# Transformer block with sparse attention, pooling, gated linear attention and output projection

A Trainium2 kernel in raw Bass, and a series of changes to it. Each change is traced through the code, then its result is given.

The kernel splits gain-scaled fp32 activations and fp32 weights into high and low parts, projects them on PE with three products per block, and spills part of the results to DRAM for later stages. Its attention part runs 48 steps, six heads of eight row tiles: PE forms the logits, DVE adds the mask and takes the row maximum, ACT takes the exponential, PE transposes the probabilities, and `pv` multiplies them with `v` into `bank[6]`. Pool normalises the query and key data of one head pair at a time in `norm_qk` and splits it per head into `qk_st` with `split_qk`, while SP loads the inputs of later stages. The output projection multiplies the mixed result by `w_out` and adds `x`. Each engine has its own instruction stream, and counted semaphores such as `qk_split`, `turned`, `pv_kept` and `wo_ready` order reads and writes between them.

## The inputs

The reference program's inputs, by name, type and shape:

~~~text
x: float32 [1, 1024, 1024]
norm_g: float32 [1, 1024]
w_in: float32 [1, 1024, 3540]
att_q_gain: float32 [1, 64]
att_k_gain: float32 [1, 64]
pool_w: float32 [1, 4, 64, 64]
pool_scale: float32 [1, 256]
gla_w_gate: float32 [1, 16, 192]
gla_b_gate: float32 [1, 192]
gla_out_gain: float32 [1, 96]
w_out: float32 [1, 1024, 1024]
~~~

## The kernel

This version passes the check below. Parts that the changes do not touch are left out, as marked.

~~~python
from contextlib import ExitStack
import numpy as np
import concourse.bass as bass
from concourse import mybir
F32 = mybir.dt.float32
F32R = mybir.dt.float32r
BF16 = mybir.dt.bfloat16
U32 = mybir.dt.uint32
I32 = mybir.dt.int32
U8 = mybir.dt.uint8
ALU = mybir.AluOpType
ACT = mybir.ActivationFunctionType
AX = mybir.AxisListType
P = 128
S = 1024
D = 1024
T = S // P
K = D // P
EPS = 1e-6
HEADS, HD = 6, 64
PAIRS = HEADS // 2
IH, IDIM = 4, 64
TOPK = 256
T0 = TOPK // P
TS = T - T0
GH, GK, GV, RANK = 4, 48, 96, 16
GP = 64
TAU = 16.0
CH = 64
WB = 384
NEG = -3.0e38
NEGM = -1.0e30
IDXW = IH * IDIM + IDIM + IH + RANK
C0 = IDXW
CW = 3 * WB
A0 = C0 + CW
AW = 4 * WB
B0 = A0 + AW
BW = 512
WCOLS = B0 + 2 * WB
BLOCK_AT = [0] + [C0 + WB * i for i in range(3)] + [A0 + WB * i for i in range(6)]
BLOCK_W = [IDXW] + [WB] * 8 + [BW - WB]
NBLK = len(BLOCK_W)
NC_UNITS = 3 * T
MOFF = [P * t * (t + 1) // 2 for t in range(T + 1)]
SOFF = [MOFF[t] - MOFF[T0] for t in range(T + 1)]
PADL = 16
CI, CC, CTI, CTS, CON, CCH, CNT, CW1 = 0, 128, 256, 384, 512, 640, 642, 674
CONSTS = 676
class Chain:
    def __init__(self, engine, sem, after_loop_wait=None):
        self.engine, self.sem, self.n, self.off = engine, sem, 0, 0
        self.after_loop_wait = after_loop_wait
    def step(self, ins):
        ins.then_inc(self.sem, 1)
        self.n += 1
    def wait(self):
        self.engine.wait_ge(self.sem, self.off + self.n)
        if self.after_loop_wait and not isinstance(self.off, int):
            self.after_loop_wait(self.engine)
    def link(self, ins):
        self.step(ins)
        self.wait()
    def loop(self, i, stride):
        self.off, self.began, self.stride = i * stride, self.n, stride
    def end(self, rounds):
        assert self.n - self.began == self.stride, (self.n - self.began, self.stride)
        self.off = 0
        self.n += self.stride * (rounds - 1)
def program(nc, d):
    ctx = ExitStack()
    with ctx:
        def sb(name, shape, dt=F32):
            return ctx.enter_context(nc.sbuf_tensor(name, shape, dt))
        def sem(name):
            return ctx.enter_context(nc.semaphore(name))
# ... lines 77 to 116 left out
        def place(items):
            with ExitStack() as layer:
                at = 0
                for name, shape, dt, first in sorted(items, key=lambda x: x[3]):
                    assert first >= at, (name, first, at)
                    if first > at:
                        layer.enter_context(nc.sbuf_tensor(f"gap_{name}", [P, first - at], U8))
                    placed[name] = layer.enter_context(nc.sbuf_tensor(name, shape, dt))
                    size = int(np.prod(shape[1:])) * {F32: 4, F32R: 4, BF16: 2, U8: 1}[dt]
                    at = first + (size + 31) // 32 * 32
                    placed.setdefault("top", 0)
                    placed["top"] = max(placed["top"], at)
        SC, RL, EV, GL = 124 * kib, 141 * kib, 150 * kib, 156 * kib
# ... lines 130 to 179 left out
        whole = ctx.enter_context(nc.sbuf_tensor("region", [P, v_["top"]], U8))
        del whole
        pA = ctx.enter_context(nc.psum_tensor("pA", [P, 2, 512], F32))
        pB = ctx.enter_context(nc.psum_tensor("pB", [P, 2, 512], F32))
        p4, p5, p6, p7 = (ctx.enter_context(nc.psum_tensor(f"p{i}", [P, 512], F32)) for i in range(4, 8))
        bank = [pA[:, 0, :], pA[:, 1, :], pB[:, 0, :], pB[:, 1, :], p4[:, :], p5[:, :], p6[:, :], p7[:, :]]
        proj_c = nc.dram_tensor("proj_c", [S, CW], F32).ap()
        proj_a = nc.dram_tensor("proj_a", [S, AW], F32).ap()
        mix_d = nc.dram_tensor("mix_d", [K - PAIRS, P, S], F32).ap()
# ... lines 189 to 207 left out
        nl_done, scaled_done, state_done, masked_done, y_done = (
            sem(n) for n in ("nl_done", "scaled_done", "state_done", "masked_done", "y_done"))
        kv_kept, y_out, gla_clear = sem("kv_kept"), sem("y_out"), sem("gla_clear")
        rdiag_ready, rstdB_made, rstdB_ready = sem("rdiag_ready"), sem("rstdB_made"), sem("rstdB_ready")
        wpd_clear, wpd_in = sem("wpd_clear"), sem("wpd_in")
        pf_made, pf_kept, silu_done = sem("pf_made"), sem("pf_kept"), sem("silu_done")
        pooled_done, yb_made, yb_done, yb_out = sem("pooled_done"), sem("yb_made"), sem("yb_done"), sem("yb_out")
        qk_in, v_in, z_in = sem("qk_in"), sem("v_in"), sem("z_in")
        qk_squared, qk_summed, qk_split = sem("qk_squared"), sem("qk_summed"), sem("qk_split")
        qk_normed = sem("qk_normed")
        turned, kept_act, kept_dve, swapped = sem("turned"), sem("kept_act"), sem("kept_dve"), [sem(f"swapped{i}") for i in range(2)]
        logits_made, logits_read, max_ready, prob_done = (
            sem(n) for n in ("logits_made", "logits_read", "max_ready", "prob_done"))
        pv_made, pv_kept, gate_silu, gate_done, mixA_done = (
            sem(n) for n in ("pv_made", "pv_kept", "gate_silu", "gate_done", "mixA_done"))
        passed = sem("passed")
        wo_in = [sem(f"wo_in{i}") for i in range(4)]
        wo_ready = sem("wo_ready")
        mix_in = sem("mix_in")
# ... lines 227 to 231 left out
        SMALL = 8 * 16
        NU = NC_UNITS + 4 * T
        NDOT = TS * IH
        NBK = NU // 4 * 16
        OUT_ORDER = [3, 4, 5, 6, 7, 0, 1, 2]
        OUT_TILES = [0, 1, 2, 3, 6, 4, 5, 7]
        YB_BANK = [1, 3, 6, 7]
        def flat(ap):
            return ap.rearrange("p a n -> p (a n)")
        def tiles(t0, n=1):
            return slice(t0 * P, (t0 + n) * P)
        def idx_kept_after(t):
            return t + 1 if t < T0 else T0 + 2 * (t + 1 - T0)
        def groups(t):
            return [range(a, min(a + 4, t + 1)) for a in range(0, t + 1, 4)]
        STEPS = HEADS * T
        QK_ROUND = 10
        head_group, prob_group, gate_group, plan = {}, {}, {}, []
        group_no = 0
        for i in range(-1, STEPS + 4):
            todo = []
            if i == -1:
                todo += [("head", (0, n)) for n in range(4)]
            elif i // T + 1 < HEADS and 3 <= i % T < 7:
                todo.append(("head", (i // T + 1, i % T - 3)))
            if i > 3 and (i - 3) % (2 * T) == 0:
# ... lines 258 to 268 left out
        def wait_kept(engine, no):
            engine.wait_ge(kept_act if by_act[no] else kept_dve, sum(a == by_act[no] for a in by_act[:no + 1]))
        def group_bank(no):
            return bank[(4, 5, 7)[no % 3]]
        def last_prob_group(s):
            return max(no for (step, _), no in prob_group.items() if step == s)
        def alone(engine):
            engine.sem_inc(passed, 1)
        @block.sync
        def _(sp):
            def load_w(n_at, width, k):
                return sp.dma_start(w_raw[:, k, 0:width], d["w"][k * P:(k + 1) * P, n_at:n_at + width])
# ... lines 281 to 290 left out
            for t in range(T):
# ... lines 292 to 294 left out
                sp.wait_ge(w_ready, t + 1)
                load_w(BLOCK_AT[1], WB, t).then_inc(w_in[t], 16)
            for k in range(K):
                sp.wait_ge(w_ready, K + k + 1)
                load_w(BLOCK_AT[2], WB, k).then_inc(w_in[k], 16)
            for n in range(1, 4):
                for t in range(T):
                    u = (n - 1) * T + t
                    sp.wait_ge(proj_kept, u + 1)
                    sp.dma_start(proj_c[tiles(t), (n - 1) * WB:n * WB], evac[:, u % 4, :]).then_inc(spilled[u % 4], 16)
                    sp.wait_ge(w_ready, K * (n + 1) + t + 1)
                    load_w(BLOCK_AT[n + 2], WB, t).then_inc(w_in[t], 16)
            for i in range(4):
                sp.wait_ge(spilled[i], NC_UNITS // 4 * 16)
            with sp.Fori(0, 2) as it:
                for b in range(2):
# ... lines 311 to 314 left out
                    for t in range(T):
                        sp.wait_ge(proj_kept, it * 16 + (NC_UNITS + 8 * b + t + 1))
                        sp.dma_start(proj_a[tiles(t), bass.ds(blk * WB, WB)], evac[:, t % 4, :]).then_inc(spilled[t % 4], 16)
                        sp.wait_ge(w_ready, it * 16 + (K * (5 + b) + t + 1))
                        sp.dma_start(w_raw[:, t, :], d["w"][t * P:(t + 1) * P, bass.ds(blk * WB + (A0 + 2 * WB), WB)]).then_inc(w_in[t], 16)
                        if t >= 6:
                            j = t - 6
                            sp.wait_ge(y_kept, it * 4 + (2 * b + j) + 2)
                            sp.dma_start(mix_d[2:5, :, bass.ds((blk * 2 + j) * P, P)].rearrange("c p n -> p c n"),
                                         yT[:, :, :]).then_inc(y_out, 16)
            for i in range(4):
                sp.wait_ge(spilled[i], NBK)
            sp.wait_ge(y_kept, T + 1)
            for w in range(2):
                sp.dma_start(raw_qk[:, w, :, :], proj_a[:, w * WB:w * WB + P].rearrange("(t p) n -> p t n", p=P)).then_inc(qk_in, 16)
            sp.wait_ge(wpd_clear, 1)
            for grp in range(4):
                o = HD * (grp % 2)
                sp.dma_start(wpd[o:o + HD, grp // 2, o:o + HD], d["pool_w"][grp]).then_inc(wpd_in, 16)
            def load_qk(p):
                for w in range(2):
                    sp.dma_start(raw_qk[:, w, :, :], proj_a[:, w * WB + p * P:w * WB + p * P + P].rearrange("(t p) n -> p t n", p=P)).then_inc(qk_in, 16)
            sp.wait_ge(qk_normed, 1)
            load_qk(1)
            sp.wait_ge(pf_made, 6)
            sp.wait_ge(w_ready, NBLK * K)
            sp.dma_start(gate[:, :, :], proj_a[:, 3 * WB:4 * WB].rearrange("(t p) n -> p t n", p=P)).then_inc(z_in, 16)
            def load_wo(n):
                k, half = n % K, n // K
                if n >= 4:
                    sp.wait_ge(wo_ready, n - 3)
                sp.dma_start(wo_raw[:, n % 4, :], d["w_out"][OUT_ORDER[k] * P:(OUT_ORDER[k] + 1) * P,
                                                            512 * half:512 * half + 512]).then_inc(wo_in[n % 4], 16)
            def swap(h):
                for half in range(2):
                    wait_kept(sp, head_group[h, 1 + 2 * half])
                    cols = slice(512 * half, 512 * half + 512)
                    for a, b in ((0, HD), (HD, 0)):
                        sp.dma_start(kT[a:a + HD, h % 2, 1, cols].bitcast(F32), kT[b:b + HD, h % 2, 0, cols].bitcast(F32)).then_inc(swapped[half], 16)
            swap(0)
            sp.wait_ge(pf_made, 8)
            sp.dma_start(v[:, :, :], proj_a[:, 2 * WB:3 * WB].rearrange("(t p) n -> p t n", p=P)).then_inc(v_in, 16)
            for n in range(4):
                load_wo(n)
            for u in range(4):
                sp.wait_ge(yb_done, u + 1)
                sp.dma_start(mix_d[u // 2, :, 512 * (u % 2):512 * (u % 2) + 512], zT[:, u // 2, 512 * (u % 2):512 * (u % 2) + 512]).then_inc(yb_out, 16)
            swap(1)
            for n in range(4, 8):
                load_wo(n)
            sp.wait_ge(qk_normed, 2)
            load_qk(2)
            for h in range(2, HEADS):
                swap(h)
                if h == 2:
                    sp.wait_ge(yb_out, 4 * 16)
                    sp.wait_ge(y_out, (T + 1) * 16)
                    for n in range(K - PAIRS):
                        sp.dma_start(mix_raw[:, n, :], mix_d[n]).then_inc(mix_in, 16)
                if h == 3:
                    for n in range(8, 12):
                        load_wo(n)
            for n in range(12, 16):
                load_wo(n)
            sp.wait_ge(turned, group_no)
            def out_at(u):
                return (tiles(OUT_TILES[u]), slice(0, 512)) if u < T else (tiles(u - T), slice(512, 1024))
            for u in range(4):
                sp.dma_start(res[:, u, :], d["x"][out_at(u)]).then_inc(res_in[u], 16)
            for u in range(2 * T):
                sp.wait_ge(out_added, u + 1)
                sp.dma_start(d["out"][out_at(u)], outb[:, u % 4, :]).then_inc(out_out[u % 4], 16)
                if u + 4 < 2 * T:
                    sp.dma_start(res[:, u % 4, :], d["x"][out_at(u + 4)]).then_inc(res_in[u % 4], 16)
# ... lines 389 to 391 left out
        def _(pe):
            def project(out, t, buf, width, first_k=0, last_k=K, ready=None):
                for k in range(first_k, last_k):
                    if ready is not None:
                        pe.wait_ge(w_ready, ready + k + 1)
                    for n, (a, w) in enumerate(((hT_hi, w_hi), (hT_hi, w_lo), (hT_lo, w_hi))):
                        last = nc.tensor.matmul(out, a[:, k, tiles(t)], w[:, buf, k, 0:width],
                                                start=(k == 0 and n == 0), stop=(k == K - 1 and n == 2))
                return last
# ... lines 401 to 418 left out
            def dots(n):
                t, h = T0 + n // IH, n % IH
                width = (t + 1) * P
                if n >= 2:
                    pe.wait_ge(dots_relu, n - 1)
                dst = (pA, pB)[n % 2]
                for c in range(0, width, 512):
                    w = min(512, width - c)
                    for m in range(2):
                        last = nc.tensor.matmul(dst[:, c // 512, 0:w], iqT[:, h, (t - T0) * P:(t - T0 + 1) * P],
                                                ikT[:, m, c:c + w], start=(m == 0), stop=(m == 1))
                last.then_inc(dots_made, 1)
            for n in range(1, 4):
                for t in range(T):
# ... lines 433 to 436 left out
                    if u >= 2:
                        pe.wait_ge(proj_kept, u - 1)
                    project(bank[4 + u % 2][:, 0:WB], t, n % 2, WB, ready=n * K if t == 0 else None).then_inc(proj_made, 1)
            pe.wait_ge(dots_relu, NDOT)
            pe.wait_ge(gla_clear, 1)
            def gla(stage_no, i, j, rounds):
                if stage_no == 1:
                    if j == 0:
                        pe.wait_ge(y_kept, i + 1)
                    pe.wait_ge(ggs_ready, i + 1)
                    nc.tensor.transpose(bank[0][0:RANK, 0:P], ggs[:, :], ident).then_inc(ggT_made, 1)
                if stage_no == 2:
                    pe.wait_ge(ggT_kept, i + 1)
                    nc.tensor.matmul(bank[1][:, 0:GH * GK], ggT[:, :], wg[:, :], start=True, stop=True).then_inc(z_made, 1)
                if stage_no == 3:
                    pe.wait_ge(nl_done, i + 1)
# ... lines 453 to 508 left out
            with pe.Fori(0, 2) as it:
                for b in range(2):
                    for t in range(T):
                        pe.wait_ge(proj_kept, it * 16 + (NC_UNITS + 8 * b + t - 1))
                        if t == 0:
                            pe.wait_ge(w_ready, it * 16 + (K * (5 + b)))
                        project(bank[4 + t % 2][:, 0:WB], t, b, WB).then_inc(proj_made, 1)
                        if t < 7:
                            gla(t + 1, it * 4 + 2 * b, 0, it * 2 + b)
# ... lines 518 to 524 left out
            for u in range(8):
# ... lines 526 to 532 left out
                for k in range(K):
                    for n, (w, a) in enumerate(((w_hi, hT_hi), (w_hi, hT_lo), (w_lo, hT_hi))):
                        last = nc.tensor.matmul(bank[4 + u % 2], w[:, buf, k, col:col + P], a[:, k, 512 * half:512 * half + 512],
                                                start=(k == 0 and n == 0), stop=(k == K - 1 and n == 2))
                last.then_inc(pf_made, 1)
            def turn(no, kind, what):
                if no >= 3:
                    wait_kept(pe, no - 3)
                if kind == "head":
                    (h, n), w = what, what[1] % 2
                    sources = [qk_st[:, w, h % 2, 4 * (n // 2) + i, :] for i in range(4)]
                    if n == 0:
                        pe.wait_ge(qk_split, h + 1)
                elif kind == "prob":
                    sources = [prob[:, what[0] % 3, kt * P:(kt + 1) * P] for kt in what[1]]
                    pe.wait_ge(prob_done, what[0] + 1)
                else:
                    p, n = what
                    sources = [gate[:, 4 * n + i, p * P:(p + 1) * P] for i in range(4)]
                    pe.wait_ge(gate_done, p + 1)
                for n, src in enumerate(sources):
                    last = nc.tensor.transpose(group_bank(no)[:, n * P:(n + 1) * P], src, ident)
                last.then_inc(turned, 1)
            def logits(s):
                h, t = s // T, s % T
                if s >= 2:
                    pe.wait_ge(logits_read, s - 1)
                if t % 4 == 0:
                    half = t // 4
                    wait_kept(pe, head_group[h, 2 * half])
                    wait_kept(pe, head_group[h, 2 * half + 1])
                    pe.wait_ge(swapped[half], 32 * (h + 1))
                width = (t + 1) * P
                dst = (pA, pB)[s % 2]
                for c in range(0, width, 512):
                    w = min(512, width - c)
                    for m in range(2):
                        last = nc.tensor.matmul(dst[:, c // 512, 0:w], qT[:, h % 2, tiles(t)], kT[:, h % 2, m, c:c + w],
                                                start=(m == 0), stop=(m == 1))
                last.then_inc(logits_made, 1)
            def pv(s):
                h, t = s // T, s % T
                if s == 0:
                    pe.wait_ge(v_in, 16)
                if s >= 1:
                    pe.wait_ge(pv_kept, s)
                for grp in groups(t):
                    wait_kept(pe, prob_group[s, tuple(grp)])
                rows = slice(HD * (h % 2), HD * (h % 2) + HD)
                for kt in range(t + 1):
                    last = nc.tensor.matmul(bank[6][rows, 0:P], v[:, kt, HD * h:HD * h + HD],
                                            probT[:, s % 2, kt, :], start=(kt == 0), stop=(kt == t))
                last.then_inc(pv_made, 1)
            pe.wait_ge(pf_kept, 8)
            for group in plan[0]:
                turn(*group)
            pe.wait_ge(wpd_in, 4 * 16)
            for u in range(4):
                m, half = u // 2, u % 2
                pe.wait_ge(pooled_done, m + 1)
# ... lines 593 to 605 left out
            def out(t, k, w_hi_, w_lo_):
                for n, (a, w) in enumerate(((mix_hi, w_hi_), (mix_hi, w_lo_), (mix_lo, w_hi_))):
                    last = nc.tensor.matmul(bank[t], a[:, k, tiles(t)], w[:, k, :],
                                            start=(k == 0 and n == 0), stop=(k == K - 1 and n == 2))
                return last
            for k in range(K):
# ... lines 612 to 614 left out
                for t in OUT_TILES:
                    if k == 0 and t == 0:
                        pe.wait_ge(logits_read, STEPS)
                    if k == 0 and t == 6:
                        for group in plan[STEPS + 4]:
                            turn(*group)
                        pe.wait_ge(pv_kept, STEPS)
                    if k == 0 and t in (4, 5, 7):
                        for no in range(group_no - 3, group_no):
# ... lines 624 to 628 left out
            for t in range(T):
                if t == 0:
                    pe.wait_ge(wo_ready, 2 * K)
                pe.wait_ge(out_added, OUT_TILES.index(t) + 1)
                for k in range(K):
                    last = out(t, k, wo_hi2, wo_lo2)
                last.then_inc(out_made, 1)
        @block.scalar
        def _(act):
# ... lines 638 to 652 left out
            def relu(n):
                t = T0 + n // IH
                act.wait_ge(dots_made, n + 1)
                if n >= 2:
                    act.wait_ge(dots_added, n - 1)
                src = flat((pA, pB)[n % 2][:, :, :])
                nc.scalar.activation(relus[:, n % 2, 0:(t + 1) * P], src[:, 0:(t + 1) * P], ACT.Relu).then_inc(dots_relu, 1)
            def keep(u_off, u, t, func, spills):
                act.wait_ge(proj_made, u_off + (u + 1))
                if spills is not None:
                    act.wait_ge(spilled[u % 4], spills)
                nc.scalar.activation(evac[:, u % 4, :], bank[4 + u % 2][:, 0:WB], func,
                                     scale=rstd[:, t:t + 1]).then_inc(proj_kept, 1)
# ... lines 666 to 673 left out
            def turn_in(i, tile_at):
                nc.scalar.activation(ggs[:, :], gg[:, bass.ds(tile_at, 1), :].rearrange("p a n -> p (a n)"), ACT.Copy).then_inc(ggs_ready, 1)
            def gla(stage_no, i, j):
# ... lines 677 to 694 left out
                if stage_no == 4:
                    act.wait_ge(qkT_made, i + 1)
                    src = bank[3].rearrange("p (a n) -> p a n", a=4)
                    nc.scalar.activation(qkT[:, j, 0:2, :], src[:, 0:2, :], ACT.Copy, scale=float(GK) ** -0.5)
                    nc.scalar.activation(qkT[:, j, 2:4, :], src[:, 2:4, :], ACT.Copy).then_inc(qkT_kept, 1)
                    for c in range(2):
                        last = nc.scalar.activation(flat(kv[:, j, c, :, :]), bank[6 + c][:, 0:2 * GV], ACT.Copy)
# ... lines 702 to 720 left out
                if stage_no == 7:
                    act.wait_ge(y_turned, i + 1)
                    act.wait_ge(y_out, i * 16 + 16)
                    nc.scalar.activation(flat(yT[:, :, :]), bank[0][:, 0:3 * P], ACT.Copy).then_inc(y_kept, 1)
            with act.Fori(0, 2) as it:
# ... lines 726 to 742 left out
            nc.scalar.activation(rstdB[:, :], flat(pA[:, :, :]), ACT.Copy).then_inc(rstdB_ready, 1)
            def squares(p):
                act.wait_ge(qk_in, p * 32 + 32)
                for w in range(2):
                    last = nc.scalar.activation(flat(sq[:, w, :, :]), flat(raw_qk[:, w, :, :]), ACT.Square)
                last.then_inc(qk_squared, 1)
            def mix_high(k):
                c = OUT_ORDER[k]
                if c >= PAIRS:
                    act.wait_ge(mix_in, 16 * (K - PAIRS))
                if k == 1:
                    act.wait_ge(pv_made, STEPS)
                if c < PAIRS:
                    act.wait_ge(mixA_done, c + 1)
                src = mix_raw[:, k, :] if c >= PAIRS else mixA[:, c, :]
                nc.scalar.activation(mix_hi[:, k, :], src, ACT.Copy).then_inc(mixhi_ready, 1)
            squares(0)
            for u in range(4, 8):
                act.wait_ge(pf_kept, u + 1)
                z = zT[:, (u - 4) // 2, 512 * (u % 2):512 * (u % 2) + 512]
                nc.scalar.activation(z, z, ACT.Silu).then_inc(silu_done, 1)
                if u == 4:
                    act.wait_ge(qk_split, 2)
                    squares(1)
            def keep_groups(i):
                for no, kind, what in plan[i + 1]:
                    if by_act[no]:
                        act.wait_ge(turned, no + 1)
                        if kind == "head":
                            (h, n) = what
                            dst = (kT[:, h % 2, 0, :] if n % 2 else qT[:, h % 2, :])[:, 512 * (n // 2):512 * (n // 2) + 512]
                        else:
                            s, grp = what
                            dst = flat(probT[:, s % 2, grp[0]:grp[-1] + 1, :])
                            if s >= 2:
                                act.wait_ge(pv_made, s - 1)
                        nc.scalar.activation(dst, group_bank(no)[:, 0:dst.shape[-1]], ACT.Copy).then_inc(kept_act, 1)
# ... lines 780 to 782 left out
            for i in range(STEPS + 4):
                if i >= 4:
# ... lines 785 to 789 left out
                    rows = slice(HD * (h % 2), HD * (h % 2) + HD)
                    nc.scalar.activation(oT[(h // 2) % 2][rows, tiles(t)], bank[6][rows, 0:P], ACT.Copy).then_inc(pv_kept, 1)
                if i < STEPS:
                    h, t = i // T, i % T
                    act.wait_ge(max_ready, i + 1)
                    nc.scalar.activation(prob[:, i % 3, 0:(t + 1) * P], prob[:, i % 3, 0:(t + 1) * P], ACT.Exp,
                                         bias=nmx[:, i % 3:i % 3 + 1], accum_out=rsum[:, h // 2, t, h % 2:h % 2 + 1]).then_inc(prob_done, 1)
                if i < STEPS + 3:
                    keep_groups(i)
                if i == QK_ROUND:
                    act.wait_ge(qk_split, 4)
                    squares(2)
                if i == STEPS - 4:
                    mix_high(0)
            for k in range(1, K):
                mix_high(k)
        @block.vector
        def _(dve):
            own = Chain(dve, dve_done)
            link = own.link
            vec = nc.vector
            dve.wait_ge(const_in, 16)
            for k in range(K):
                dve.wait_ge(xT_in[k % 4], 16 * (k // 4 + 1))
                link(vec.tensor_scalar(hT_hi[:, k, :], xT_raw[:, k % 4, :], norm_g[:, k:k + 1], None, ALU.mult))
                vec.scalar_tensor_tensor(out=hT_lo[:, k, :], in0=xT_raw[:, k % 4, :], scalar=norm_g[:, k:k + 1],
                                         in1=hT_hi[:, k, :].bitcast(F32), op0=ALU.mult, op1=ALU.subtract).then_inc(hT_ready, 1)
            dve.sem_inc(y_done, 2)
            dve.wait_ge(rstd_ready, 1)
# ... lines 819 to 832 left out
            for n in range(NDOT):
# ... lines 834 to 837 left out
                if h == 0:
                    vec.tensor_scalar(sc, relus[:, n % 2, 0:(t + 1) * P], wgt, None, ALU.mult).then_inc(dots_added, 1)
                else:
                    dve.wait_ge(dots_added, n)
                    vec.scalar_tensor_tensor(out=sc, in0=relus[:, n % 2, 0:(t + 1) * P], scalar=wgt, in1=sc,
                                             op0=ALU.mult, op1=ALU.add).then_inc(dots_added, 1)
                if h == IH - 1:
                    dve.wait_ge(dots_added, n + 1)
                    diag = scores[:, SOFF[t] + t * P:SOFF[t + 1]]
                    own.step(vec.tensor_tensor(diag, diag, causal, ALU.add))
            own.wait()
            def count(thresholds, op, dst):
                for t in range(T0, T):
                    at = thresholds if isinstance(thresholds, float) else thresholds[:, t - T0:t - T0 + 1]
                    last = vec.tensor_scalar(out=seen[:, SOFF[t]:SOFF[t + 1]], in0=scores[:, SOFF[t]:SOFF[t + 1]], scalar1=at,
                                             scalar2=None, op0=op, op1=ALU.add, accum_out=dst[:, t - T0:t - T0 + 1])
                link(last)
# ... lines 855 to 889 left out
            def keep(u):
                dve.wait_ge(pf_made, u + 1)
                m, half = u // 2, u % 2
                cols = slice(512 * half, 512 * half + 512)
                dst = uT[:, m, PADL + 512 * half:PADL + 512 * half + 512] if m < 2 else zT[:, m - 2, cols]
                vec.tensor_tensor(dst, bank[4 + u % 2], rstdB[:, cols], ALU.mult).then_inc(pf_kept, 1)
            def add_shifted(dst, src, shift, rows):
                link(vec.tensor_tensor(dst[rows, shift:PADL + S], src[rows, shift:PADL + S], src[rows, 0:PADL + S - shift], ALU.add))
            def pool(m):
                dve.wait_ge(pf_kept, 2 * m + 2)
                a, b, u_ = win[:, 0, :], win[:, 1, :], uT[:, m, :]
                both, low, high = slice(0, P), slice(0, HD), slice(HD, P)
                add_shifted(a, u_, 1, both)
                if m == 0:
                    add_shifted(b, a, 2, high)
                else:
                    add_shifted(b, a, 2, both)
                    add_shifted(a, b, 4, both)
                    add_shifted(b, a, 8, high)
                for r, w in ((low, a), (high, b)):
                    head, rest = slice(PADL, 2 * PADL), slice(2 * PADL, PADL + S)
                    link(vec.tensor_tensor(w[r, head], w[r, head], pool_cnt[r, m, :], ALU.mult))
                    own.step(vec.tensor_tensor(u_[r, head], w[r, head], u_[r, head], ALU.subtract))
                    link(vec.scalar_tensor_tensor(out=u_[r, rest], in0=w[r, rest], scalar=pool_w1[r, m:m + 1], in1=u_[r, rest],
                                                  op0=ALU.mult, op1=ALU.subtract))
                dve.sem_inc(pooled_done, 1)
            def sums(p):
                dve.wait_ge(qk_squared, p + 1)
                vec.tensor_reduce(ssq[:, :], sq[:, :, :, :].rearrange("p w t (h n) -> p (w t h) n", h=2), axis=AX.X,
                                  op=ALU.add).then_inc(qk_summed, 1)
            keep(0)
            sums(0)
            for u in range(1, 4):
                keep(u)
            pool(0)
            for u in range(4, 6):
                keep(u)
            pool(1)
            sums(1)
            for u in range(6, 8):
                keep(u)
            def keep_groups(i):
                for no, kind, what in plan[i + 1]:
                    if by_act[no]:
                        continue
                    dve.wait_ge(turned, no + 1)
                    if kind == "gate":
                        p, n = what
                        cols = slice(512 * n, 512 * n + 512)
                        dve.wait_ge(pv_kept, (p + 1) * 2 * T)
                        vec.tensor_tensor(mixA[:, p, cols], group_bank(no), oT[p % 2][:, cols], ALU.mult).then_inc(kept_dve, 1)
                        if n == 1:
                            wait_kept(dve, no)
                            dve.sem_inc(mixA_done, 1)
                        continue
                    if kind == "head":
                        (h, n) = what
                        dst = (kT[:, h % 2, 0, :] if n % 2 else qT[:, h % 2, :])[:, 512 * (n // 2):512 * (n // 2) + 512]
                    else:
                        s, grp = what
                        dst = flat(probT[:, s % 2, grp[0]:grp[-1] + 1, :])
                        if s >= 2:
                            dve.wait_ge(pv_made, s - 1)
                    vec.tensor_copy(dst, group_bank(no)[:, 0:dst.shape[-1]]).then_inc(kept_dve, 1)
# ... lines 954 to 960 left out
            def mix_low(k):
                c = OUT_ORDER[k]
                dve.wait_ge(mixhi_ready, k + 1)
                src = mix_raw[:, k, :] if c >= PAIRS else mixA[:, c, :]
                vec.tensor_tensor(mix_lo[:, k, :], src, mix_hi[:, k, :].bitcast(F32), ALU.subtract).then_inc(mixlo_ready, 1)
            g_all = gate[:, :, :].rearrange("p t (h n) -> p t h n", n=HD)
            for i in range(STEPS + 4):
                if i < STEPS:
# ... lines 969 to 971 left out
                    if i >= 3:
                        dve.wait_ge(turned, last_prob_group(i - 3) + 1)
                    vec.tensor_tensor_reduce(out=prob[:, i % 3, 0:width], in0=flat((pA, pB)[i % 2][:, :, :])[:, 0:width],
                                             in1=mask[:, MOFF[t]:MOFF[t + 1]], scale=1.0, scalar=NEG, op0=ALU.add, op1=ALU.max,
                                             accum_out=mx[:, i % 3:i % 3 + 1]).then_inc(logits_read, 1)
                    dve.wait_ge(logits_read, i + 1)
                    vec.tensor_scalar(nmx[:, i % 3:i % 3 + 1], mx[:, i % 3:i % 3 + 1], -1.0, None, ALU.mult).then_inc(max_ready, 1)
                if i % (2 * T) == 1 and i > 1:
                    p = i // (2 * T) - 1
                    dve.wait_ge(prob_done, (p + 1) * 2 * T)
                    link(vec.reciprocal(flat(rinv[:, p, :, :]), flat(rsum[:, p, :, :])))
                    dve.wait_ge(gate_silu, 1)
                    g = g_all[:, :, 2 * p:2 * p + 2, :]
                    vec.tensor_tensor(g, g, rinv[:, p, :, :, None].broadcast_to([P, T, 2, HD]), ALU.mult).then_inc(gate_done, 1)
                keep_groups(i)
                if i == QK_ROUND + 1:
                    sums(2)
                if i == STEPS - 3:
                    mix_low(0)
            for k in range(1, K):
                mix_low(k)
            for u in range(2 * T):
                dve.wait_ge(out_made, u + 1)
                dve.wait_ge(res_in[u % 4], 16 * (u // 4 + 1))
                if u >= 4:
                    dve.wait_ge(out_out[u % 4], 16 * (u // 4))
                vec.tensor_tensor(outb[:, u % 4, :], bank[OUT_TILES[u] if u < T else u - T], res[:, u % 4, :], ALU.add).then_inc(out_added, 1)
        @block.gpsimd
        def _(pool):
# ... lines 1001 to 1003 left out
            def split_w(buf, k, width, arrived):
                pool.wait_ge(w_in[k], arrived)
                if not isinstance(arrived, int):
                    alone(pool)
                link(gp.tensor_scalar(w_hi[:, buf, k, 0:width], w_raw[:, k, 0:width], 1.0, 1.0, ALU.mult, ALU.mult))
                gp.tensor_tensor(w_lo[:, buf, k, 0:width], w_raw[:, k, 0:width], w_hi[:, buf, k, 0:width].bitcast(F32),
                                 ALU.subtract).then_inc(w_ready, 1)
            own.step(gp.memset(neghalf[:, :], -0.5))
            for n in range(5):
# ... lines 1013 to 1027 left out
            def gla(stage_no, i, j, rounds):
# ... lines 1029 to 1040 left out
                if stage_no == 4:
# ... lines 1042 to 1046 left out
                    for c in range(2):
                        n = 2 * j + c
                        for p in range(2):
                            own.step(gp.tensor_scalar(state[:, n + 1, p, :], state[:, n, p, :], dec[:, j, 2 * p + c:2 * p + c + 1], 1.0, ALU.mult, ALU.mult))
                        own.wait()
                        own.step(gp.tensor_tensor(flat(state[:, n + 1, :, :]), flat(state[:, n + 1, :, :]), flat(kv[:, j, c, :, :]), ALU.add))
                        own.wait()
                    pool.sem_inc(state_done, 1)
                if stage_no == 5:
# ... lines 1056 to 1077 left out
                            gla(t, it * 4 + (2 * b + 1), 1, it * 2 + b)
                own.end(2)
            for i in range(4):
                pool.wait_ge(spilled[i], NBK)
            link(gp.memset(wpd[:, :, :], 0.0))
            pool.sem_inc(wpd_clear, 1)
            pool.wait_ge(proj_made, T * 7)
            for k in range(K):
                split_w(1, k, BLOCK_W[9], 16 * 10)
            def norm_qk(p):
                pool.wait_ge(qk_in, p * 32 + 32)
                pool.wait_ge(qk_summed, p + 1)
                link(gp.tensor_scalar(rtmp[:, :], ssq[:, :], 1.0 / HD, EPS, ALU.mult, ALU.add))
                link(gp.tensor_tensor(rqk[:, :], rtmp[:, :], neghalf[:, :], ALU.pow))
                link(gp.tensor_scalar(rqk[:, 0:2 * T], rqk[:, 0:2 * T], HD ** -0.5, 1.0, ALU.mult, ALU.mult))
                for w in range(2):
                    raw = raw_qk[:, w, :, :].rearrange("p t (h n) -> p (t h) n", h=2)
                    nrm = sq[:, w, :, :].rearrange("p t (h n) -> p (t h) n", h=2)
                    link(gp.tensor_tensor(nrm, raw, rqk[:, 2 * T * w:2 * T * w + 2 * T, None].broadcast_to([P, 2 * T, HD]), ALU.mult))
                    own.step(gp.tensor_tensor(nrm, nrm, (qgain, kgain)[w][:, None, :].broadcast_to([P, 2 * T, HD]), ALU.mult))
                own.wait()
                pool.sem_inc(qk_normed, 1)
            def split_qk(h):
                if h >= 2:
                    pool.wait_ge(turned, head_group[h - 2, 3] + 1)
                for w in range(2):
                    st = qk_st[:, w, h % 2, :, :]
                    src = sq[:, w, :, HD * (h % 2):HD * (h % 2) + HD]
                    link(gp.tensor_scalar(st[:, :, 0:HD].bitcast(F32R), src, 1.0, 1.0, ALU.mult, ALU.mult))
                    last = gp.tensor_tensor(st[:, :, HD:P], src, st[:, :, 0:HD], ALU.subtract)
                last.then_inc(qk_split, 1)
            def split_wo(n, hi, lo):
                pool.wait_ge(wo_in[n % 4], 16 * (n // 4 + 1))
                k = n % K
                link(gp.tensor_scalar(hi[:, k, :], wo_raw[:, n % 4, :], 1.0, 1.0, ALU.mult, ALU.mult))
                gp.tensor_tensor(lo[:, k, :], wo_raw[:, n % 4, :], hi[:, k, :].bitcast(F32), ALU.subtract).then_inc(wo_ready, 1)
            norm_qk(0)
            split_qk(0)
            split_qk(1)
            norm_qk(1)
            split_qk(2)
            for n in range(4):
                split_wo(n, wo_hi, wo_lo)
            split_qk(3)
            norm_qk(2)
            split_qk(4)
            for n in range(4, K):
                split_wo(n, wo_hi, wo_lo)
            split_qk(5)
            pool.wait_ge(turned, head_group[HEADS - 1, 3] + 1)
            for n in range(K, 2 * K):
                split_wo(n, wo_hi2, wo_lo2)
def kernel(x, norm_g, w_in, att_q_gain, att_k_gain, pool_w, pool_scale, gla_w_gate, gla_b_gate,
           gla_out_gain, w_out):
    import concourse.bacc as bacc
    from concourse.bass_utils import run_bass_kernel_spmd as run
    def cols(a, b):
        return np.asarray(w_in)[0][:, a:b]
    def rows(a, n):
        return np.ascontiguousarray(np.broadcast_to(np.asarray(a).reshape(1, n), (P, n)))
    at = np.cumsum([0, 384, 384, 384, 384, 256, 64, 4, 256, 256, 192, 192, 384, 16, 384])
# ... lines 1139 to 1168 left out
    d = {n: nc.dram_tensor(f"in_{n}", a.shape, F32, kind="ExternalInput").ap() for n, a in arrays.items()}
    d["out"] = nc.dram_tensor("out_dram", (S, D), F32, kind="ExternalOutput").ap()
# ... lines 1171 to 1174 left out
~~~

## The check

Each version is built for the chip and then run in the instruction-level simulator with its race detector on. The run must end, and the outputs must be finite and agree with the reference within bounds. A version can fail by a data race (a PSUM bank conflict among them), a semaphore race, a deadlock, NaN or inf, wrong values, a read of memory that it has not written, or a refusal by the build. The simulator fills memory that was never written with NaN and refuses most reads of bytes that still belong to an earlier tile.

## Change 1, to the kernel above

~~~diff
--- before.py
+++ after.py
@@ -245,7 +245,7 @@
         def groups(t):
             return [range(a, min(a + 4, t + 1)) for a in range(0, t + 1, 4)]
         STEPS = HEADS * T
-        QK_ROUND = 10
+        QK_ROUND = (0, 13)
         head_group, prob_group, gate_group, plan = {}, {}, {}, []
         group_no = 0
         for i in range(-1, STEPS + 4):
@@ -331,52 +331,50 @@
             for grp in range(4):
                 o = HD * (grp % 2)
                 sp.dma_start(wpd[o:o + HD, grp // 2, o:o + HD], d["pool_w"][grp]).then_inc(wpd_in, 16)
-            def load_qk(p):
-                for w in range(2):
-                    sp.dma_start(raw_qk[:, w, :, :], proj_a[:, w * WB + p * P:w * WB + p * P + P].rearrange("(t p) n -> p t n", p=P)).then_inc(qk_in, 16)
-            sp.wait_ge(qk_normed, 1)
-            load_qk(1)
             sp.wait_ge(pf_made, 6)
             sp.wait_ge(w_ready, NBLK * K)
             sp.dma_start(gate[:, :, :], proj_a[:, 3 * WB:4 * WB].rearrange("(t p) n -> p t n", p=P)).then_inc(z_in, 16)
+            sp.wait_ge(pf_made, 8)
+            sp.dma_start(v[:, :, :], proj_a[:, 2 * WB:3 * WB].rearrange("(t p) n -> p t n", p=P)).then_inc(v_in, 16)
             def load_wo(n):
                 k, half = n % K, n // K
                 if n >= 4:
                     sp.wait_ge(wo_ready, n - 3)
                 sp.dma_start(wo_raw[:, n % 4, :], d["w_out"][OUT_ORDER[k] * P:(OUT_ORDER[k] + 1) * P,
                                                             512 * half:512 * half + 512]).then_inc(wo_in[n % 4], 16)
+            def load_qk(p):
+                for w in range(2):
+                    sp.dma_start(raw_qk[:, w, :, :], proj_a[:, w * WB + p * P:w * WB + p * P + P].rearrange("(t p) n -> p t n", p=P)).then_inc(qk_in, 16)
             def swap(h):
                 for half in range(2):
                     wait_kept(sp, head_group[h, 1 + 2 * half])
                     cols = slice(512 * half, 512 * half + 512)
                     for a, b in ((0, HD), (HD, 0)):
                         sp.dma_start(kT[a:a + HD, h % 2, 1, cols].bitcast(F32), kT[b:b + HD, h % 2, 0, cols].bitcast(F32)).then_inc(swapped[half], 16)
-            swap(0)
-            sp.wait_ge(pf_made, 8)
-            sp.dma_start(v[:, :, :], proj_a[:, 2 * WB:3 * WB].rearrange("(t p) n -> p t n", p=P)).then_inc(v_in, 16)
             for n in range(4):
                 load_wo(n)
+            swap(0)
             for u in range(4):
                 sp.wait_ge(yb_done, u + 1)
                 sp.dma_start(mix_d[u // 2, :, 512 * (u % 2):512 * (u % 2) + 512], zT[:, u // 2, 512 * (u % 2):512 * (u % 2) + 512]).then_inc(yb_out, 16)
-            swap(1)
+            sp.wait_ge(qk_normed, 1)
+            load_qk(1)
             for n in range(4, 8):
                 load_wo(n)
+            sp.wait_ge(yb_out, 4 * 16)
+            sp.wait_ge(y_out, (T + 1) * 16)
+            for n in range(K - PAIRS):
+                sp.dma_start(mix_raw[:, n, :], mix_d[n]).then_inc(mix_in, 16)
+            swap(1)
             sp.wait_ge(qk_normed, 2)
             load_qk(2)
+            for n in range(8, 12):
+                load_wo(n)
             for h in range(2, HEADS):
                 swap(h)
-                if h == 2:
-                    sp.wait_ge(yb_out, 4 * 16)
-                    sp.wait_ge(y_out, (T + 1) * 16)
-                    for n in range(K - PAIRS):
-                        sp.dma_start(mix_raw[:, n, :], mix_d[n]).then_inc(mix_in, 16)
-                if h == 3:
-                    for n in range(8, 12):
-                        load_wo(n)
             for n in range(12, 16):
                 load_wo(n)
-            sp.wait_ge(turned, group_no)
+            sp.wait_ge(gate_done, PAIRS)
             def out_at(u):
                 return (tiles(OUT_TILES[u]), slice(0, 512)) if u < T else (tiles(u - T), slice(512, 1024))
             for u in range(4):
@@ -541,8 +539,8 @@
                 if kind == "head":
                     (h, n), w = what, what[1] % 2
                     sources = [qk_st[:, w, h % 2, 4 * (n // 2) + i, :] for i in range(4)]
-                    if n == 0:
-                        pe.wait_ge(qk_split, h + 1)
+                    if n == 0 and h % 2 == 0:
+                        pe.wait_ge(qk_split, h // 2 + 1)
                 elif kind == "prob":
                     sources = [prob[:, what[0] % 3, kt * P:(kt + 1) * P] for kt in what[1]]
                     pe.wait_ge(prob_done, what[0] + 1)
@@ -574,8 +572,8 @@
                 h, t = s // T, s % T
                 if s == 0:
                     pe.wait_ge(v_in, 16)
-                if s >= 1:
-                    pe.wait_ge(pv_kept, s)
+                if s >= 4:
+                    pe.wait_ge(pv_kept, s - 3)
                 for grp in groups(t):
                     wait_kept(pe, prob_group[s, tuple(grp)])
                 rows = slice(HD * (h % 2), HD * (h % 2) + HD)
@@ -761,9 +759,6 @@
                 act.wait_ge(pf_kept, u + 1)
                 z = zT[:, (u - 4) // 2, 512 * (u % 2):512 * (u % 2) + 512]
                 nc.scalar.activation(z, z, ACT.Silu).then_inc(silu_done, 1)
-                if u == 4:
-                    act.wait_ge(qk_split, 2)
-                    squares(1)
             def keep_groups(i):
                 for no, kind, what in plan[i + 1]:
                     if by_act[no]:
@@ -796,9 +791,10 @@
                                          bias=nmx[:, i % 3:i % 3 + 1], accum_out=rsum[:, h // 2, t, h % 2:h % 2 + 1]).then_inc(prob_done, 1)
                 if i < STEPS + 3:
                     keep_groups(i)
-                if i == QK_ROUND:
-                    act.wait_ge(qk_split, 4)
-                    squares(2)
+                if i in QK_ROUND:
+                    p = QK_ROUND.index(i) + 1
+                    act.wait_ge(qk_split, 2 * p)
+                    squares(p)
                 if i == STEPS - 4:
                     mix_high(0)
             for k in range(1, K):
@@ -925,7 +921,6 @@
             for u in range(4, 6):
                 keep(u)
             pool(1)
-            sums(1)
             for u in range(6, 8):
                 keep(u)
             def keep_groups(i):
@@ -984,8 +979,8 @@
                     g = g_all[:, :, 2 * p:2 * p + 2, :]
                     vec.tensor_tensor(g, g, rinv[:, p, :, :, None].broadcast_to([P, T, 2, HD]), ALU.mult).then_inc(gate_done, 1)
                 keep_groups(i)
-                if i == QK_ROUND + 1:
-                    sums(2)
+                if i - 1 in QK_ROUND:
+                    sums(QK_ROUND.index(i - 1) + 1)
                 if i == STEPS - 3:
                     mix_low(0)
             for k in range(1, K):
~~~

The change reorders SP's loads, moves `squares` for later pairs to rounds 0 and 13 and `sums` to rounds 1 and 14, and alters waits in `turn`, `pv` and before `res`. Two things are to be checked: whether the `qk_split` count in `turn` covers the `qk_st` half each head reads, and whether `pv_kept` at `s - 3` keeps `pv` from overwriting `bank[6]` columns ACT has yet to copy.

`split_qk(h)` ends in `last.then_inc(qk_split, 1)`, and Pool calls it once per head, so `qk_split` is 1 after head 0, 2 after head 1 and 6 after head 5. In `turn`, head h reads `qk_st[:, w, h % 2, ...]`. The test `if n == 0 and h % 2 == 0:` waits for 1, 2 and 3 at heads 0, 2 and 4, and for nothing at odd heads. Head 1's first group, planned for round 3, thus reads half 1 of `qk_st` with only head 0's split counted. `split_qk(1)` can still be writing that half, so the read is a race. ACT's wait for 2 stands on ACT's queue, after round 0's `Exp`. Heads 2 and 4 also wait too low: 2 for 3, and 3 for 5.

`pv` still writes `bank[6][rows, 0:P]` at every step, the columns that ACT copies before raising `pv_kept`. With `s - 3`, pv(1) can overwrite step 0's result: a second fault. ACT's copies begin in round 4 (`if i >= 4:`), while head 1's first group belongs to round 3, so `qk_st` is met first.

Verdict: it fails with a data race.

Result: the version failed with a data race.

~~~text
RaceCondition: Single-core race (core 0)
READ(qk_st) without proper synchronization with prior op WRITE(qk_st) which is Pool instruction #328, but this READ is only synchronized with Pool instructions through #327.
Prior Instruction I-6520 :  PL TensorScalarPtr out=[dt.float32r@qk_st_set+1024:[[4096, 128], [128, 8], [1, 64]]] in=[dt.float32@sq_set+64:[[2048, 128], [128, 8], [1, 64]], 1, 1] op0=AluOpType.mult reverse0=False op1=AluOpType.mult reverse1=False apply_transpose=False is_tensor_scalar_addr=False is_scalar_tensor_tensor=False is_tensor_tensor_scan=False negate_second_output=False  update:S[pool_done]++1
[cut]
~~~

## Change 2, to the kernel above

This one passes the check and is taken as given; later changes start from it.

~~~diff
--- before.py
+++ after.py
@@ -245,7 +245,7 @@
         def groups(t):
             return [range(a, min(a + 4, t + 1)) for a in range(0, t + 1, 4)]
         STEPS = HEADS * T
-        QK_ROUND = 10
+        QK_ROUND = (0, 13)
         head_group, prob_group, gate_group, plan = {}, {}, {}, []
         group_no = 0
         for i in range(-1, STEPS + 4):
@@ -331,49 +331,47 @@
             for grp in range(4):
                 o = HD * (grp % 2)
                 sp.dma_start(wpd[o:o + HD, grp // 2, o:o + HD], d["pool_w"][grp]).then_inc(wpd_in, 16)
-            def load_qk(p):
-                for w in range(2):
-                    sp.dma_start(raw_qk[:, w, :, :], proj_a[:, w * WB + p * P:w * WB + p * P + P].rearrange("(t p) n -> p t n", p=P)).then_inc(qk_in, 16)
-            sp.wait_ge(qk_normed, 1)
-            load_qk(1)
             sp.wait_ge(pf_made, 6)
             sp.wait_ge(w_ready, NBLK * K)
             sp.dma_start(gate[:, :, :], proj_a[:, 3 * WB:4 * WB].rearrange("(t p) n -> p t n", p=P)).then_inc(z_in, 16)
+            sp.wait_ge(pf_made, 8)
+            sp.dma_start(v[:, :, :], proj_a[:, 2 * WB:3 * WB].rearrange("(t p) n -> p t n", p=P)).then_inc(v_in, 16)
             def load_wo(n):
                 k, half = n % K, n // K
                 if n >= 4:
                     sp.wait_ge(wo_ready, n - 3)
                 sp.dma_start(wo_raw[:, n % 4, :], d["w_out"][OUT_ORDER[k] * P:(OUT_ORDER[k] + 1) * P,
                                                             512 * half:512 * half + 512]).then_inc(wo_in[n % 4], 16)
+            def load_qk(p):
+                for w in range(2):
+                    sp.dma_start(raw_qk[:, w, :, :], proj_a[:, w * WB + p * P:w * WB + p * P + P].rearrange("(t p) n -> p t n", p=P)).then_inc(qk_in, 16)
             def swap(h):
                 for half in range(2):
                     wait_kept(sp, head_group[h, 1 + 2 * half])
                     cols = slice(512 * half, 512 * half + 512)
                     for a, b in ((0, HD), (HD, 0)):
                         sp.dma_start(kT[a:a + HD, h % 2, 1, cols].bitcast(F32), kT[b:b + HD, h % 2, 0, cols].bitcast(F32)).then_inc(swapped[half], 16)
-            swap(0)
-            sp.wait_ge(pf_made, 8)
-            sp.dma_start(v[:, :, :], proj_a[:, 2 * WB:3 * WB].rearrange("(t p) n -> p t n", p=P)).then_inc(v_in, 16)
             for n in range(4):
                 load_wo(n)
+            swap(0)
             for u in range(4):
                 sp.wait_ge(yb_done, u + 1)
                 sp.dma_start(mix_d[u // 2, :, 512 * (u % 2):512 * (u % 2) + 512], zT[:, u // 2, 512 * (u % 2):512 * (u % 2) + 512]).then_inc(yb_out, 16)
-            swap(1)
+            sp.wait_ge(qk_split, 1)
+            load_qk(1)
             for n in range(4, 8):
                 load_wo(n)
-            sp.wait_ge(qk_normed, 2)
+            sp.wait_ge(yb_out, 4 * 16)
+            sp.wait_ge(y_out, (T + 1) * 16)
+            for n in range(K - PAIRS):
+                sp.dma_start(mix_raw[:, n, :], mix_d[n]).then_inc(mix_in, 16)
+            swap(1)
+            sp.wait_ge(qk_split, 2)
             load_qk(2)
+            for n in range(8, 12):
+                load_wo(n)
             for h in range(2, HEADS):
                 swap(h)
-                if h == 2:
-                    sp.wait_ge(yb_out, 4 * 16)
-                    sp.wait_ge(y_out, (T + 1) * 16)
-                    for n in range(K - PAIRS):
-                        sp.dma_start(mix_raw[:, n, :], mix_d[n]).then_inc(mix_in, 16)
-                if h == 3:
-                    for n in range(8, 12):
-                        load_wo(n)
             for n in range(12, 16):
                 load_wo(n)
             sp.wait_ge(turned, group_no)
@@ -761,9 +759,6 @@
                 act.wait_ge(pf_kept, u + 1)
                 z = zT[:, (u - 4) // 2, 512 * (u % 2):512 * (u % 2) + 512]
                 nc.scalar.activation(z, z, ACT.Silu).then_inc(silu_done, 1)
-                if u == 4:
-                    act.wait_ge(qk_split, 2)
-                    squares(1)
             def keep_groups(i):
                 for no, kind, what in plan[i + 1]:
                     if by_act[no]:
@@ -796,9 +791,10 @@
                                          bias=nmx[:, i % 3:i % 3 + 1], accum_out=rsum[:, h // 2, t, h % 2:h % 2 + 1]).then_inc(prob_done, 1)
                 if i < STEPS + 3:
                     keep_groups(i)
-                if i == QK_ROUND:
-                    act.wait_ge(qk_split, 4)
-                    squares(2)
+                if i in QK_ROUND:
+                    p = QK_ROUND.index(i) + 1
+                    act.wait_ge(qk_split, 2 * p)
+                    squares(p)
                 if i == STEPS - 4:
                     mix_high(0)
             for k in range(1, K):
@@ -925,7 +921,6 @@
             for u in range(4, 6):
                 keep(u)
             pool(1)
-            sums(1)
             for u in range(6, 8):
                 keep(u)
             def keep_groups(i):
@@ -984,8 +979,8 @@
                     g = g_all[:, :, 2 * p:2 * p + 2, :]
                     vec.tensor_tensor(g, g, rinv[:, p, :, :, None].broadcast_to([P, T, 2, HD]), ALU.mult).then_inc(gate_done, 1)
                 keep_groups(i)
-                if i == QK_ROUND + 1:
-                    sums(2)
+                if i - 1 in QK_ROUND:
+                    sums(QK_ROUND.index(i - 1) + 1)
                 if i == STEPS - 3:
                     mix_low(0)
             for k in range(1, K):
~~~

## Change 3, on top of change 2

~~~diff
--- before.py
+++ after.py
@@ -351,13 +351,15 @@
                     cols = slice(512 * half, 512 * half + 512)
                     for a, b in ((0, HD), (HD, 0)):
                         sp.dma_start(kT[a:a + HD, h % 2, 1, cols].bitcast(F32), kT[b:b + HD, h % 2, 0, cols].bitcast(F32)).then_inc(swapped[half], 16)
+            swap(0)
+            sp.wait_ge(pf_made, 8)
+            sp.dma_start(v[:, :, :], proj_a[:, 2 * WB:3 * WB].rearrange("(t p) n -> p t n", p=P)).then_inc(v_in, 16)
             for n in range(4):
                 load_wo(n)
-            swap(0)
             for u in range(4):
                 sp.wait_ge(yb_done, u + 1)
                 sp.dma_start(mix_d[u // 2, :, 512 * (u % 2):512 * (u % 2) + 512], zT[:, u // 2, 512 * (u % 2):512 * (u % 2) + 512]).then_inc(yb_out, 16)
-            sp.wait_ge(qk_split, 1)
+            sp.wait_ge(qk_normed, 1)
             load_qk(1)
             for n in range(4, 8):
                 load_wo(n)
@@ -366,7 +368,7 @@
             for n in range(K - PAIRS):
                 sp.dma_start(mix_raw[:, n, :], mix_d[n]).then_inc(mix_in, 16)
             swap(1)
-            sp.wait_ge(qk_split, 2)
+            sp.wait_ge(qk_normed, 2)
             load_qk(2)
             for n in range(8, 12):
                 load_wo(n)
~~~

The change puts `swap(0)`, a `pf_made` wait and a DMA into `v` ahead of the first `load_wo` calls, and makes `load_qk` wait for `qk_normed`. Two things are to be checked: whether every DMA into `v` is complete when `pv` passes `v_in` at 16, and whether the `qk_normed` counts place each `load_qk` after the last read of `raw_qk`'s previous contents.

In the version it starts from, SP already waits for `pf_made` at 8 and fills `v[:, :, :]`, adding 16 to `v_in`, just ahead of `load_wo`. The added lines issue the same DMA again, into the same bytes and on the same semaphore. Between the two, `swap(0)` waits only for head groups to be kept, and the second `sp.wait_ge(pf_made, 8)` is already met. Neither names `v_in`. The Trainium skill's DMA page says that writes of two DMAs on one queue are not ordered and that only the full completion count shows data landed, so the second write of `v` races the first. `v_in` now totals 32 while `pv` passes at 16, and two DMAs in flight can fill that count between them before the first has landed.

Pool raises `qk_normed` after `own.wait()` in `norm_qk(p)`, so counts 1 and 2 follow its reads of `raw_qk` for pairs 0 and 1. ACT's reads in `squares(p)` precede them through `sums(p)` and `qk_summed` at p + 1. Both `load_qk` calls are ordered; the change breaks at `v`.

Verdict: it fails with a data race.

Result: the version failed with a data race.

~~~text
RaceCondition: Single-core race (core 0)
WRITE(v) without proper synchronization with prior op WRITE(v) that updates v_in to 16, but this WRITE only waited on v_in >= 0. Both are SDMA packets (numbered per (queue, engine) ring, over the whole run, in the order their producers registered them): prior is packets on HWDGE queue of SP (qSPDynamicHW) engines 0,1,2,3,4,5,6,7,8,9,10,11,12,13,14,15 (#183 on engine 0); current is packets on HWDGE queue of SP (qSPDynamicHW) engines 0,1,2,3,4,5,6,7,8,9,10,11,12,13,14,15 (#188 on engine 0): same ring (engine 0), but no packet from #183 up to (not including) #188 carries DMB or WB, and a bit on t [cut]
[cut]
~~~

## Change 4, on top of change 2

~~~diff
--- before.py
+++ after.py
@@ -357,7 +357,7 @@
             for u in range(4):
                 sp.wait_ge(yb_done, u + 1)
                 sp.dma_start(mix_d[u // 2, :, 512 * (u % 2):512 * (u % 2) + 512], zT[:, u // 2, 512 * (u % 2):512 * (u % 2) + 512]).then_inc(yb_out, 16)
-            sp.wait_ge(qk_split, 1)
+            sp.wait_ge(qk_normed, 1)
             load_qk(1)
             for n in range(4, 8):
                 load_wo(n)
@@ -366,7 +366,7 @@
             for n in range(K - PAIRS):
                 sp.dma_start(mix_raw[:, n, :], mix_d[n]).then_inc(mix_in, 16)
             swap(1)
-            sp.wait_ge(qk_split, 2)
+            sp.wait_ge(qk_normed, 2)
             load_qk(2)
             for n in range(8, 12):
                 load_wo(n)
@@ -572,13 +572,13 @@
                 h, t = s // T, s % T
                 if s == 0:
                     pe.wait_ge(v_in, 16)
-                if s >= 1:
-                    pe.wait_ge(pv_kept, s)
+                if s >= 4:
+                    pe.wait_ge(pv_kept, s - 3)
                 for grp in groups(t):
                     wait_kept(pe, prob_group[s, tuple(grp)])
                 rows = slice(HD * (h % 2), HD * (h % 2) + HD)
                 for kt in range(t + 1):
-                    last = nc.tensor.matmul(bank[6][rows, 0:P], v[:, kt, HD * h:HD * h + HD],
+                    last = nc.tensor.matmul(bank[6][rows, (s % 4) * P:(s % 4 + 1) * P], v[:, kt, HD * h:HD * h + HD],
                                             probT[:, s % 2, kt, :], start=(kt == 0), stop=(kt == t))
                 last.then_inc(pv_made, 1)
             pe.wait_ge(pf_kept, 8)
~~~

The change makes `load_qk` wait for `qk_normed`, gives `pv` one of four column ranges of `bank[6]` by `s % 4`, and relaxes its `pv_kept` wait to `s - 3`. Two things are to be checked: whether ACT's copy into `oT` reads the columns that `pv` wrote for that step, and whether the relaxed wait keeps PE's writes to `bank[6]` clear of ACT's pending reads.

ACT's copy into `oT` reads `bank[6][rows, 0:P]` at every step, and the change leaves that line alone. `pv` now writes columns `(s % 4) * P` onward, so step 0 lands in 0 to 127, step 1 in 128 to 255, step 2 in 256 to 383 and step 3 in 384 to 511. Only steps with `s % 4` equal to 0 are copied from the columns they were written to; the others would give wrong values in `oT`.

The new wait starts at s = 4, so pv(1) waits for no `pv_kept` at all. Its remaining waits, `wait_kept` on the step's prob groups, count copies out of `group_bank`, not the copy out of `bank[6]`. ACT can therefore be reading step 0's result on partitions 0 to 63 while PE writes step 1 on the same partitions of that bank. The Trainium skill's PSUM page says that two engines on one bank and quadrant collide even at disjoint columns, and that the hardware does not arbitrate. This collision is met first: pv(1) makes it while step 0's copy, whose columns are right, is pending, and step 1's wrong copy comes only later.

Verdict: it fails with a data race.

Result: the version failed with a data race.

~~~text
PsumBankConflict: PSUM bank conflict (core 0): PE WRITE(p6) and the earlier Activation READ(p6) both use PSUM bank 6, partitions 0-31, and nothing orders them: the earlier instruction is Activation instruction #321 and engine PE is only synchronized with Activation instructions through #320. Two engines may not access one 2048-byte PSUM bank within the same 32-partition quadrant at the same time, reads included and whether or not their bytes overlap (here partitions 0-63 on Activation and 0-63 on PE): the bank is one single-ported RAM per partition and the hardware does not arbitrate. On trn2 the NEFF runs to completion and NRT reports TRAINIUM_NC_ERROR_TYPE_PSUM_COLLISION (NRT_EXEC_COMPLETED_WITH_ERR, code 1004), a colliding read can return corrupted data and a colliding Activation or DVE write is mostly dropped; measured for every pairing of a PE write, an Activation read or write and a DVE read or write in one block, clean across quadrants and across banks. Order the two with a semaphore wait, or put them on different banks. (neuron-cc's scheduler fences such pairs, in a pass concourse does not run; Tile serializes the accesses to each PSUM bank.)
[cut]
~~~
